# Projection-weight ring widened from six to seven slots, with load order, high/rest splitting points and next-layer prefetch in the two-layer sparse-attention step

A Trainium2 kernel in raw Bass, reviewed for correctness before it was run.

## The reference

~~~python
import math
import jax, jax.numpy as jnp
from jax import lax
import numpy as np
D_MODEL = 1024
BATCH = 1
SEQ = 512
DEPTH = 2
DEC_BATCH = 8
DEC_SEQ = 1
PAST_LEN = 256
PAGE_SIZE = 128
N_META = 16
D_MIX = D_MODEL
HEAD_DIM = 64
D_A = D_MIX // 2
N_HEADS_A = D_A // HEAD_DIM
ROPE_THETA = 500000.0
N_IDX_HEADS = 8
D_IDX = 32
TOPK_MAX = 256
Q_BLOCK = 128
D_B = D_MIX // 4
POOL_WINDOWS = (2, 4, 8, 16)
N_POOL_GROUPS = 4
POOL_GROUP = D_B // N_POOL_GROUPS
POOL_STATE = 16 - 1
D_C = D_MIX - D_A - D_B
CONV_WIDTH = 31
CONV_STATE = CONV_WIDTH - 1
EPS = 1e-6
IN_SPLITS = (D_A, D_A, D_A, D_A, N_IDX_HEADS * D_IDX, N_IDX_HEADS, D_IDX, D_B, D_B, D_C, D_C, D_C)
N_IN = 4 * D_A + N_IDX_HEADS * D_IDX + N_IDX_HEADS + D_IDX + 2 * D_B + 3 * D_C
kernel_name = 'hybrid_dsa_pool_conformer_step'
def rms_norm(x, g):
    xf = x.astype(jnp.float32)
    y = xf * lax.rsqrt(jnp.mean(xf * xf, axis=-1, keepdims=True) + EPS)
    return (y * g.astype(jnp.float32)).astype(x.dtype)
def layer_norm(x, g, b):
    xf = x.astype(jnp.float32)
    mu = jnp.mean(xf, axis=-1, keepdims=True)
    xc = xf - mu
    var = jnp.mean(xc * xc, axis=-1, keepdims=True)
    y = xc * lax.rsqrt(var + EPS) * g.astype(jnp.float32) + b.astype(jnp.float32)
    return y.astype(x.dtype)
def partial_rope(x, pos):
    rot = x.shape[-1] // 4
    half = rot // 2
    inv = ROPE_THETA ** (-(jnp.arange(half, dtype=jnp.float32) / half))
    ang = pos.astype(jnp.float32)[:, None] * inv[None, :]
    cos = jnp.cos(ang)[None, :, None, :]
    sin = jnp.sin(ang)[None, :, None, :]
    x1 = x[..., :half].astype(jnp.float32)
    x2 = x[..., half:rot].astype(jnp.float32)
    r = jnp.concatenate([x1 * cos - x2 * sin, x2 * cos + x1 * sin], axis=-1).astype(x.dtype)
    return jnp.concatenate([r, x[..., rot:]], axis=-1)
def split_columns(z):
    parts, start = [], 0
    for width in IN_SPLITS:
        parts.append(z[..., start:start + width])
        start += width
    return parts
def project(x, pos, norm_g_l, w_in_l, q_norm_g_l, k_norm_g_l):
    b, t = x.shape[0], x.shape[1]
    h = rms_norm(x, norm_g_l)
    z = jnp.einsum('btd,dn->btn', h, w_in_l)
    q, k, v, ga, qi, wi, ki, ub, gb, cv, cg, gc = split_columns(z)
    q = partial_rope(rms_norm(q.reshape(b, t, N_HEADS_A, HEAD_DIM), q_norm_g_l), pos)
    k = partial_rope(rms_norm(k.reshape(b, t, N_HEADS_A, HEAD_DIM), k_norm_g_l), pos)
    v = v.reshape(b, t, N_HEADS_A, HEAD_DIM)
    qi = partial_rope(qi.reshape(b, t, N_IDX_HEADS, D_IDX), pos)
    ki = partial_rope(ki[:, :, None, :], pos)[:, :, 0]
    uc = cv * jax.nn.sigmoid(cg)
    return q, k, v, ga, qi, wi, ki, ub, gb, uc, gc
def indexer_scores(qi, wi, ki):
    dots = jnp.einsum('bqhd,bsd->bqhs', qi, ki).astype(jnp.float32) * (D_IDX ** -0.5)
    w = wi.astype(jnp.float32) * (N_IDX_HEADS ** -0.5)
    return jnp.einsum('bqh,bqhs->bqs', w, jax.nn.relu(dots))
def gathered_attention(q, k_sel, v_sel, valid):
    s = jnp.einsum('bqhd,bqkhd->bqhk', q, k_sel).astype(jnp.float32) * (HEAD_DIM ** -0.5)
    s = jnp.where(valid[:, :, None, :], s, -jnp.inf)
    p = jax.nn.softmax(s, axis=-1)
    return jnp.einsum('bqhk,bqkhd->bqhd', p.astype(v_sel.dtype), v_sel)
def prompt_sparse_attention(q, k, v, qi, wi, ki, top_k):
    b, t = q.shape[0], q.shape[1]
    n_blk = -(-t // Q_BLOCK)
    pad = n_blk * Q_BLOCK - t
    def blocks(a):
        a = jnp.pad(a, [(0, 0), (0, pad)] + [(0, 0)] * (a.ndim - 2))
        return jnp.swapaxes(a.reshape((b, n_blk, Q_BLOCK) + a.shape[2:]), 0, 1)
    key_pos = jnp.arange(t, dtype=jnp.int32)
    def one_block(args):
        i, q_b, qi_b, wi_b = args
        q_pos = i * Q_BLOCK + jnp.arange(Q_BLOCK, dtype=jnp.int32)
        sc = indexer_scores(qi_b, wi_b, ki)
        adm = key_pos[None, :] <= q_pos[:, None]
        sc = jnp.where(adm[None], sc, -jnp.inf)
        _, idx = lax.top_k(sc, top_k)
        valid = idx <= q_pos[None, :, None]
        k_sel = jax.vmap(lambda kk, ii: kk[ii])(k, idx)
        v_sel = jax.vmap(lambda vv, ii: vv[ii])(v, idx)
        return gathered_attention(q_b, k_sel, v_sel, valid)
    o = lax.map(one_block, (jnp.arange(n_blk, dtype=jnp.int32), blocks(q), blocks(qi), blocks(wi)))
    o = jnp.swapaxes(o, 0, 1).reshape(b, n_blk * Q_BLOCK, N_HEADS_A, HEAD_DIM)[:, :t]
    return o.reshape(b, t, D_A)
def sample_sparse_attention(q, k_new, v_new, qi, wi, ki_new, cache_k_l, cache_v_l, cache_ki_l, page_table, top_k):
    db, ts = q.shape[0], q.shape[1]
    ki_past = cache_ki_l[page_table].reshape(db, PAST_LEN, D_IDX)
    ki_all = jnp.concatenate([ki_past, ki_new], axis=1)
    sc = indexer_scores(qi, wi, ki_all)
    q_pos = PAST_LEN + jnp.arange(ts, dtype=jnp.int32)
    key_pos = jnp.arange(PAST_LEN + ts, dtype=jnp.int32)
    sc = jnp.where((key_pos[None, :] <= q_pos[:, None])[None], sc, -jnp.inf)
    _, idx = lax.top_k(sc, top_k)
    valid = idx <= q_pos[None, :, None]
    in_past = idx < PAST_LEN
    pidx = jnp.minimum(idx, PAST_LEN - 1)
    phys = jax.vmap(lambda pt, ii: pt[ii])(page_table, pidx // PAGE_SIZE)
    off = pidx % PAGE_SIZE
    nidx = jnp.clip(idx - PAST_LEN, 0, ts - 1)
    k_sel = jnp.where(in_past[..., None, None], cache_k_l[phys, off],
                      jax.vmap(lambda kk, ii: kk[ii])(k_new, nidx))
    v_sel = jnp.where(in_past[..., None, None], cache_v_l[phys, off],
                      jax.vmap(lambda vv, ii: vv[ii])(v_new, nidx))
    o = gathered_attention(q, k_sel, v_sel, valid)
    return o.reshape(db, ts, D_A)
def pool_branch(u, prev, pos, w_groups, scale):
    b, t = u.shape[0], u.shape[1]
    p = prev.shape[1]
    ext = jnp.concatenate([prev, u], axis=1)
    cs = jnp.pad(jnp.cumsum(ext.astype(jnp.float32), axis=1), ((0, 0), (1, 0), (0, 0)))
    upto = cs[:, p + 1:p + 1 + t]
    groups = []
    for g, win in enumerate(POOL_WINDOWS):
        lo, hi = g * POOL_GROUP, (g + 1) * POOL_GROUP
        before = cs[:, p + 1 - win:p + 1 - win + t, lo:hi]
        cnt = jnp.minimum(pos + 1, win).astype(jnp.float32)[None, :, None]
        groups.append((upto[..., lo:hi] - before) / cnt - u[..., lo:hi].astype(jnp.float32))
    d = jnp.stack(groups, axis=2).astype(u.dtype)
    y = jnp.einsum('btgi,gio->btgo', d, w_groups).reshape(b, t, D_B)
    return y * scale, ext[:, -POOL_STATE:]
def conv_branch(u, prev, w, bias, g, beta):
    ext = jnp.concatenate([prev, u], axis=1)
    y = lax.conv_general_dilated(ext, w[:, None, :], window_strides=(1,), padding='VALID',
                                 dimension_numbers=('NWC', 'WIO', 'NWC'), feature_group_count=D_C)
    y = jax.nn.silu(layer_norm(y + bias, g, beta))
    return y, ext[:, -CONV_STATE:]
def merge_groups(att, ga, pool, gb, conv, gc, w_out_l):
    y = jnp.concatenate([att * jax.nn.silu(ga), pool * jax.nn.silu(gb), conv * jax.nn.silu(gc)], axis=-1)
    return jnp.einsum('btm,md->btd', y, w_out_l)
def setup_inputs(seed: int = 0) -> dict:
    key = jax.random.key(seed)
    ks = jax.random.split(key, 20)
    n_pages = PAST_LEN // PAGE_SIZE
    n_used = DEC_BATCH * n_pages
    n_phys = n_used + n_used // 4
    f32 = jnp.float32
    nrm = lambda k, shape, s: jax.random.normal(k, shape, f32) * s
    page_table = jax.random.permutation(ks[0], n_phys)[:n_used].reshape(DEC_BATCH, n_pages).astype(jnp.int32)
    return {
        'x_prompt': nrm(ks[1], (BATCH, SEQ, D_MODEL), 1.0),
        'x_sample': nrm(ks[2], (DEC_BATCH, DEC_SEQ, D_MODEL), 1.0),
        'cache_k': nrm(ks[3], (DEPTH, n_phys, PAGE_SIZE, N_HEADS_A, HEAD_DIM), 1.0),
        'cache_v': nrm(ks[4], (DEPTH, n_phys, PAGE_SIZE, N_HEADS_A, HEAD_DIM), 1.0),
        'cache_kidx': nrm(ks[5], (DEPTH, n_phys, PAGE_SIZE, D_IDX), 1.0),
        'state_pool': nrm(ks[6], (DEPTH, DEC_BATCH, POOL_STATE, D_B), 1.0),
        'state_conv': nrm(ks[7], (DEPTH, DEC_BATCH, CONV_STATE, D_C), 1.0),
        'page_table': page_table,
        'meta_tokens': nrm(ks[8], (N_META, D_MODEL), 1.0),
        'norm_g': 1.0 + nrm(ks[9], (DEPTH, D_MODEL), 0.02),
        'w_in': nrm(ks[10], (DEPTH, D_MODEL, N_IN), D_MODEL ** -0.5),
        'q_norm_g': 1.0 + nrm(ks[11], (DEPTH, HEAD_DIM), 0.02),
        'k_norm_g': 1.0 + nrm(ks[12], (DEPTH, HEAD_DIM), 0.02),
        'pool_w': nrm(ks[13], (DEPTH, N_POOL_GROUPS, POOL_GROUP, POOL_GROUP), POOL_GROUP ** -0.5),
        'pool_scale': 1.0 + nrm(ks[14], (DEPTH, D_B), 0.02),
        'conv_w': nrm(ks[15], (DEPTH, CONV_WIDTH, D_C), CONV_WIDTH ** -0.5),
        'conv_b': nrm(ks[16], (DEPTH, D_C), 0.02),
        'conv_norm_g': 1.0 + nrm(ks[17], (DEPTH, D_C), 0.02),
        'conv_norm_b': nrm(ks[18], (DEPTH, D_C), 0.02),
        'w_out': nrm(ks[19], (DEPTH, D_MIX, D_MODEL), D_MIX ** -0.5),
    }
def reference(x_prompt, x_sample, cache_k, cache_v, cache_kidx, state_pool, state_conv, page_table,
              meta_tokens, norm_g, w_in, q_norm_g, k_norm_g, pool_w, pool_scale,
              conv_w, conv_b, conv_norm_g, conv_norm_b, w_out):
    b = x_prompt.shape[0]
    t = SEQ + N_META
    meta = jnp.broadcast_to(meta_tokens[None].astype(x_prompt.dtype), (b, N_META, D_MODEL))
    hp = jnp.concatenate([meta, x_prompt], axis=1)
    hs = x_sample
    pos_p = jnp.arange(t, dtype=jnp.int32)
    pos_s = PAST_LEN + jnp.arange(DEC_SEQ, dtype=jnp.int32)
    topk_p = min(TOPK_MAX, t // 4)
    topk_s = min(TOPK_MAX, (PAST_LEN + DEC_SEQ) // 4)
    kp, vp, kip, plp, cvp = [], [], [], [], []
    kss, vss, kis, pls, cvs = [], [], [], [], []
    for l in range(DEPTH):
        q, k, v, ga, qi, wi, ki, ub, gb, uc, gc = project(hp, pos_p, norm_g[l], w_in[l], q_norm_g[l], k_norm_g[l])
        att = prompt_sparse_attention(q, k, v, qi, wi, ki, topk_p)
        pool, pool_st = pool_branch(ub, jnp.zeros((b, POOL_STATE, D_B), ub.dtype), pos_p, pool_w[l], pool_scale[l])
        conv, conv_st = conv_branch(uc, jnp.zeros((b, CONV_STATE, D_C), uc.dtype), conv_w[l], conv_b[l],
                                    conv_norm_g[l], conv_norm_b[l])
        hp = hp + merge_groups(att, ga, pool, gb, conv, gc, w_out[l])
        kp.append(k); vp.append(v); kip.append(ki); plp.append(pool_st); cvp.append(conv_st)
        q, k, v, ga, qi, wi, ki, ub, gb, uc, gc = project(hs, pos_s, norm_g[l], w_in[l], q_norm_g[l], k_norm_g[l])
        att = sample_sparse_attention(q, k, v, qi, wi, ki, cache_k[l], cache_v[l], cache_kidx[l], page_table, topk_s)
        pool, pool_st = pool_branch(ub, state_pool[l], pos_s, pool_w[l], pool_scale[l])
        conv, conv_st = conv_branch(uc, state_conv[l], conv_w[l], conv_b[l], conv_norm_g[l], conv_norm_b[l])
        hs = hs + merge_groups(att, ga, pool, gb, conv, gc, w_out[l])
        kss.append(k); vss.append(v); kis.append(ki); pls.append(pool_st); cvs.append(conv_st)
    y_prompt = hp[:, N_META:]
    y_sample = hs
    new_k_prompt = jnp.stack(kp, axis=0)
    new_v_prompt = jnp.stack(vp, axis=0)
    new_kidx_prompt = jnp.stack(kip, axis=0)
    new_pool_prompt = jnp.stack(plp, axis=0)
    new_conv_prompt = jnp.stack(cvp, axis=0)
    new_k_sample = jnp.stack(kss, axis=0)
    new_v_sample = jnp.stack(vss, axis=0)
    new_kidx_sample = jnp.stack(kis, axis=0)
    new_pool_sample = jnp.stack(pls, axis=0)
    new_conv_sample = jnp.stack(cvs, axis=0)
    return (y_prompt, y_sample, new_k_prompt, new_v_prompt, new_kidx_prompt, new_pool_prompt, new_conv_prompt,
            new_k_sample, new_v_sample, new_kidx_sample, new_pool_sample, new_conv_sample)
_drawn_inputs = setup_inputs
def setup_inputs(seed=0):
    import zlib
    import numpy as np
    out = dict(_drawn_inputs(seed))
    spreads = {}
    factors = {'q_norm_g': 8.0,
     'k_norm_g': 3.055,
     'pool_scale': 5.687,
     'conv_b': 5.561,
     'conv_norm_g': 7.799,
     'conv_norm_b': 16.023}
    for name, (base, spread) in spreads.items():
        noise = np.random.default_rng([zlib.crc32(name.encode()), seed]).standard_normal(out[name].shape)
        drawn = base * np.exp(spread * noise) if base else spread * noise
        out[name] = __import__('jax').numpy.asarray(drawn.astype(out[name].dtype))
    for name, factor in factors.items():
        out[name] = (out[name] * factor).astype(out[name].dtype)
    return out
~~~

## The kernel before

This version passed the check below.

Parts that the change does not touch are left out, as marked.

~~~python
from contextlib import ExitStack
import numpy as np
import concourse.bass as bass
from concourse import mybir
F32 = mybir.dt.float32
F32R = mybir.dt.float32r
I32 = mybir.dt.int32
ALU = mybir.AluOpType
ACT = mybir.ActivationFunctionType
AX = mybir.AxisListType
D_MODEL, SEQ, N_META, DEPTH = 1024, 512, 16, 2
N_SAMPLE, PAST, PAGE = 8, 256, 128
N_PAGES = PAST // PAGE
HEADS, HD = 8, 64
IH, ID = 8, 32
TOPK_P, TOPK_S = 132, 64
THETA = 500000.0
EPS = 1e-6
WINDOWS = (2, 4, 8, 16)
POOL_STATE, CONV_STATE, CONV_W = 15, 30, 31
D_B = D_C = 256
NTOK = SEQ + N_META
TOK = NTOK + N_SAMPLE
HALF = TOK // 2
KC = D_MODEL // 128
START = [0, 16, 144, 272, 400]
ROWS = [16, 128, 128, 128, 128]
NT = len(START)
XCOL = [0, 24, 152, 280, 408]
ROWS_P = [N_SAMPLE + N_META, 128, 128, 128, 128]
XT = N_SAMPLE + TOK
SKIP = [N_SAMPLE, 0, 0, 0, 0]
MAXR = 128
SR = 128
WIDTH = [START[i] + ROWS[i] for i in range(NT)]
LN_ROWS = [128, 128, 128, 128, TOK - 512]
SENT = (-TOPK_P) % 8
ROUNDS = (TOPK_P + SENT) // 8
NEG, GONE, CUT, BIG = -1e30, -3e38, -2e38, 3e38
C_Q, C_K, C_V, C_GA, C_I, C_UB, C_GB, C_CV, C_GC = 0, 512, 1024, 1536, 2048, 2344, 2600, 2856, 3368
GROUPS = [("cv", C_CV, 256, 4), ("cg", C_CV + 256, 256, 4), ("idx", C_I, 296, 2), ("k", C_K, 512, 2), ("q", C_Q, 512, 2),
          ("v", C_V, 512, 2), ("ub", C_UB, 256, 4), ("gb", C_GB, 256, 4), ("gc", C_GC, 256, 4), ("ga0", C_GA, 256, 4),
          ("ga1", C_GA + 256, 256, 4)]
G = {name: g for g, (name, _, _, _) in enumerate(GROUPS)}
SLOTS_OF = [KC // per for _, _, _, per in GROUPS]
FIRST = [sum(SLOTS_OF[:g]) for g in range(len(GROUPS) + 1)]
LOADS = [(g, q) for g in range(len(GROUPS)) for q in range(SLOTS_OF[g])] + [(len(GROUPS) + g, q) for g in range(2) for q in range(2)]
LOAD_OF = {x: m for m, x in enumerate(LOADS)}
W_SLOTS = 6
def slot(m):
    return m % W_SLOTS if m < FIRST[-1] else m - FIRST[-1] + W_SLOTS - 4
AHEAD = SLOTS_OF[0]
BEFORE = [max([x for x in range(m) if slot(x) == slot(m)], default=None) for m in range(len(LOADS))]
NTH = [1 + sum(1 for x in range(AHEAD, m) if slot(x) == slot(m)) for m in range(len(LOADS))]
REST_ON_POOL = [FIRST[G["q"]], FIRST[G["q"]] + 1, FIRST[G["v"]], FIRST[G["v"]] + 1] + list(range(FIRST[G["ub"]], FIRST[-1]))
PIPE = 5
def plan():
    fill = [("ub", m, h) for m in (0, 1) for h in range(2)] + [("mean", 0, 0), ("mean", 0, 1), ("ub", 2, 0), ("ub", 2, 1),
            ("lnsum", 0, 0), ("ub", 3, 0), ("ub", 3, 1), ("gc", 0, 0), ("lnrow", 0, 0), ("lnrow", 0, 1), ("gc", 0, 1),
            ("gc", 1, 0), ("gc", 1, 1)] + [("ga", m, h) for m in range(4) for h in range(2)]
    steps = [[] for _ in range(NT * HEADS + PIPE)]
    free = [n for n in range(30) if n < 8 or n % 4 != 1 or n == 29]
    for n, u in zip(free, fill):
        steps[n].append(u)
    assert len(free) >= len(fill)
    steps[30] += [("pool", m, h) for m in range(2) for h in range(2)]
    for n, m in zip((31, 32, 33, 34, 35, 36, 37, 38), range(KC)):
# ... lines 68 to 74 left out
PLAN = plan()
OUT_PART = [(0, HALF), (HALF, START[4]), (START[4], TOK)]
CONV_ORDER = [("conv", m, h) for m, h in ((0, 0), (1, 0), (0, 1), (1, 1), (2, 0), (2, 1), (3, 0), (3, 1))]
EARLY = (CONV_ORDER
         + [("idx", i, 0) for i in range(NT)]
         + [(n, i, 0) for n in ("k", "q", "v") for i in range(NT)])
UNITS = EARLY + [u for step in PLAN for u in step] + [("out", m, 2) for m in range(KC)]
NUM = {u: n for n, u in enumerate(UNITS)}
ON_ACT = ("idx", "k", "v", "q", "lnrow", "meta", "turn")
LAST_UNIT = [("conv", 1, 1), ("conv", 3, 1), ("idx", 4, 0), ("k", 4, 0), ("q", 4, 0), ("v", 4, 0), ("ub", 1, 1), ("ub", 3, 1),
             ("gc", 1, 1), ("ga", 1, 1), ("ga", 3, 1)]
OUT_UNITS = [("out", m, h) for h in range(3) for m in range(KC)]
Y_SPANS = [(XCOL[i], 128) for i in range(1, NT)] + [(0 + TOK, N_SAMPLE)]
Y_TURNS = [(0, 0), (0, 1), (1, 0), (1, 1), (2, 0), (2, 1), (3, 0), (4, 0), (3, 1), (4, 1)]
Y_NEEDS = [4, 8, 12, 16, 12, 16, 20, 20, 24, 24]
Y_AFTER = [0, 0, 1, 1, 2, 2, 5, 5, 7, 7]
PIECES = [(i, h, a, b) for pair in ((1, 2), (3, 4)) for h in range(IH) for i in pair
          for a, b in ([(0, WIDTH[i])] if WIDTH[i] <= 512 else [(0, WIDTH[i] // 2), (WIDTH[i] // 2, WIDTH[i])])]
ITEMS = [(i, h) for i in range(NT) for h in range(HEADS)]
K_ID, K_ROT, K_CNT, K_WIN, K_E, K_ET, K_TRI = 0, 128, 128 + 48 * NT, 160 + 48 * NT, 162 + 48 * NT, 226 + 48 * NT, 234 + 48 * NT
K_END = K_TRI + MAXR
ACC_END = len(PIECES) + 4
GATES = [(u, {"ub": 2, "gc": 6, "ga": 0}[u[0]] + u[1]) for step in PLAN for u in step
         if u[0] in ("gc", "ga") or u[0] == "ub" and u[1] >= 2]
GATE_OF = {u: g for g, (u, _) in enumerate(GATES)}
IX_K, IX_Q = 4, 4
HIGH_AT = {1: 22, 2: 23, 3: 24, 4: 25, 7: 26, 8: 27, 13: 28, 14: 29}
REST_J = (3, 7)
TAPS_IDX, TAPS_K, TAPS_Q = 8, (3, 3, 3, 3, 3), (2, 2, 2, 1, 1)
NO_ROUND = (7, 9, 10, 12, 16, 18, 20)
ROUNDS_EARLY = 3
CONV_END, PD_END, LN_END = 2 * CONV_W + 6, 14, 7
SD = {"isc": 3, "logit_in": 29, "negmax": 31, "etp": 34}
SX = {"pool_diff": 9, "pool_diff2": 10, "ln_diag": 12, "ln_mul": 16, "ln_tanh": 17, "pages": 18, "swish": 20, "index": 26,
# ... lines 109 to 144 left out
def program(nc, a, o):
    ctx = ExitStack()
    with ctx:
        def sb(name, *shape, dt=F32):
            return ctx.enter_context(nc.sbuf_tensor(name, list(shape), dt))
        def ps(name, *shape):
            return ctx.enter_context(nc.psum_tensor(name, list(shape), F32))
        stages = []
        def stage(name, step=1):
            stages.append(Stage(ctx.enter_context(nc.semaphore(name)), step))
# ... lines 155 to 168 left out
        with nc.sbuf_tensor("x_lo", [128, KC, XT], F32R) as x_lo:
# ... lines 170 to 172 left out
        with nc.sbuf_tensor("W_r", [128, W_SLOTS, 4, 512], F32R) as W_r:
            pass
        W = sb("W", 128, W_SLOTS, 4, 512)
        kT = sb("kT", 128, 4, TOK)
        qT = sb("qT", 128, 4, TOK)
        V = sb("V", 128, NT, 512)
# ... lines 179 to 200 left out
        KV = sb("KV", 128, 4, 512)
# ... lines 202 to 249 left out
        R = ps("R", 128, 4, 512)
        A = ps("A", 128, 4, 512)
# ... lines 252 to 280 left out
        pre_x = [queue(f"x{i}_loaded") for i in range(NT)]
        pre_w = [queue(f"first_w{m}_loaded") for m in range(AHEAD)]
        pre_ones, pre_turned, pre_hi, pre_kept = stage("ones_set"), stage("x_turned"), stage("x_high"), stage("x_rest")
        pre_par_t, pre_par_k, pre_half, pre_sq = stage("params_turned"), stage("params_kept"), stage("params_half"), stage("x_sumsq")
# ... lines 285 to 336 left out
        def first_vector(dve):
# ... lines 338 to 350 left out
            pre_half.did(dve.tensor_scalar(prm_half[:, :, :], params[:, :, 8:16], 0.5, None, ALU.mult))
            for m in range(AHEAD):
                dve.wait_ge(*pre_w_hi.at(4 * m + 4))
                split_rest(dve, 0, m, pre_w_lo)
            x_rest(3)
            x_rest(4)
        def first_scalar(act):
# ... lines 358 to 370 left out
            act.wait_ge(*pre_par_k.at(DEPTH))
            for m in range(AHEAD):
                act.wait_ge(*pre_w[m].at(16))
                split_high(act, 0, m, pre_w_hi)
# ... lines 375 to 383 left out
        pre_w_hi, pre_w_lo = stage("first_w_high"), stage("first_w_rest")
        w_in_s = [queue(f"w_loaded{s}") for s in range(W_SLOTS)]
        gam_s, pw_s, kic_s, state_s = queue("gamma_loaded"), queue("pool_w_loaded"), queue("kidx_loaded"), queue("states_loaded")
        zero_s = stage("pool_w_zeroed")
# ... lines 388 to 428 left out
        def wait_split(eng, l, m):
            on_pool = sum(1 for x in REST_ON_POOL if x <= m)
            if m < AHEAD:
                eng.wait_ge(*(next_lo.at(0) if l else pre_w_lo.at(4 * m + 4)))
                return
            if m in REST_ON_POOL:
                eng.wait_ge(*lo2_s.at(on_pool))
            else:
                eng.wait_ge(*lo_s.at(m + 1 - AHEAD - on_pool))
        def bank(u):
            return (NUM[u] + 2) % 4 if NUM[u] < len(EARLY) else NUM[u] % 2
# ... lines 440 to 445 left out
        NUM_D = {u: n for u, (s, n) in ev_of.items() if s is evD}
        EVS_D = len(NUM_D)
# ... lines 448 to 456 left out
        def sync_layer(sp, l):
            z_dram, qkv_dram = a["z_rows"], a["qkv_rows"]
            if l == 0:
                sp.wait_ge(*pre_table.at(16))
                pages.extend(sp.value_load(table[0:1, n:n + 1], min_val=0, max_val=a["cache_k"].shape[1] - 1)
                             for n in range(N_SAMPLE * N_PAGES))
            def w_load(m):
                g, q = LOADS[m]
                if BEFORE[m] is not None:
# ... lines 466 to 468 left out
                    else:
                        sp.wait_ge(*free_s.at(sum(1 for x in LOADS[:BEFORE[m] + 1] if x[0] < len(GROUPS) and x[1] < SLOTS_OF[x[0]] - 1)))
                if g < len(GROUPS):
                    src, dst = w_source(l, m), w_raw(m)
                else:
                    src = dr(l, "w_out").rearrange("a (k p) n -> p (a k) n", p=128)[:, 4 * q:4 * q + 4, 512 * (g - len(GROUPS)):][:, :, 0:512]
                    dst = W[:, slot(m), :, :]
                w_in_s[slot(m)].did(sp.dma_start(dst, src))
            def kv_load(n):
                name = "cache_k" if n < 16 else "cache_v"
                if 4 <= n < 20:
                    sp.wait_ge(*kr_s.at(n - 3))
                elif n >= 20:
                    sp.wait_ge(*spv_s.at(n - 19))
                src = a[name][l:l + 1, bass.ds(pages[n % 16], 1)].rearrange("a b p h d -> (a b p) (h d)")
                kv_s[n % 4].did(sp.dma_start(KV[:, n % 4, :], src))
            def store(dst, src):
                store_s.did(sp.dma_start(dst, src))
            def w_first():
                for m in range(AHEAD, 6):
                    if l and m < 4:
                        sp.wait_ge(*unit_s.at(NUM["out", 3, 2] + 1 - len(UNITS)))
                    elif l:
                        sp.wait_ge(*unit_s.at(0))
                    w_load(m)
            if l == 0:
                w_first()
            else:
                sp.wait_ge(*kz_s.at(0))
                sp.wait_ge(*ixp_s.at(0))
                sp.wait_ge(*evD.at(NUM_D["pool", 1, 1] - EVS_D))
            gam_s.did(sp.dma_start(gam[:, 0, :], dr(l, "k_norm_g").broadcast_to([128, HD])))
            gam_s.did(sp.dma_start(gam[:, 1, :], dr(l, "q_norm_g").broadcast_to([128, HD])))
            sc = dr(l, "state_conv").rearrange("a (g b) j c -> (a g) (b j) c", g=2)
            for g in range(2):
                state_s.did(sp.dma_start(st_in[0:120, g, :], sc[g]))
            state_s.did(sp.dma_start(stp_in[0:120, :], dr(l, "state_pool").rearrange("a b j c -> (a b j) c")))
            store(dr(l, "new_conv_sample")[:, :, 0:CONV_STATE - 1, :], dr(l, "state_conv")[:, :, 1:CONV_STATE, :])
            store(dr(l, "new_pool_sample")[:, :, 0:POOL_STATE - 1, :], dr(l, "state_pool")[:, :, 1:POOL_STATE, :])
            sp.wait_ge(*zero_s.at(0 if l else 1))
            for g in range(4):
                lo = 64 * (g % 2)
                pw_s.did(sp.dma_start(pwb[lo:lo + 64, g // 2, lo:lo + 64], dr(l, "pool_w")[:, g].rearrange("a i o -> (a i) o")))
            if l:
                w_first()
            w_load(6)
            w_load(7)
            for n in range(N_SAMPLE * N_PAGES):
                kic_s.did(sp.dma_start(kic[:, n // N_PAGES, n % N_PAGES, :],
                                       a["cache_kidx"][l:l + 1, bass.ds(pages[n], 1)].rearrange("a b p d -> (a b p) d")))
            if l:
                sp.wait_ge(*spv_s.at(0))
            for n in range(4):
                kv_load(n)
            for m in range(8, 14):
                w_load(m)
            for i in range(NT):
                sp.wait_ge(*idxz_s.at(i + 1))
                kx_s.did(sp.dma_start(dr(l, "new_kidx_prompt").rearrange("a b t d -> (a b t) d")[START[i]:START[i] + ROWS[i]],
                             zi[SKIP[i]:ROWS_P[i], i, 256:288]))
            kx_s.did(sp.dma_start(dr(l, "new_kidx_sample").rearrange("a b t d -> (a b t) d"), zi[0:8, 0, 256:288]))
            row_z.did(sp.dma_start(z_dram, zi[0:8, 0, :]))
            def k_store(i):
                sp.wait_ge(*kz_s.at(i + 1))
                out_s[i % 3].did(sp.dma_start(dr(l, "new_k_prompt").rearrange("a b t h d -> (a b t) (h d)")[START[i]:START[i] + ROWS[i]],
                             kz[SKIP[i]:ROWS_P[i], i % 3, :]))
                if i == 0:
                    out_s[0].did(sp.dma_start(dr(l, "new_k_sample").rearrange("a b t h d -> (a b t) (h d)"), kz[0:8, 0, :]))
                    row_k.did(sp.dma_start(qkv_dram[1], kz[0:8, 0, :]))
            for i in range(2):
                k_store(i)
            for m in range(14, 18):
                w_load(m)
            for i in range(2, NT):
                k_store(i)
            sp.wait_ge(*kz_s.at(NT + 1))
            row_q.did(sp.dma_start(qkv_dram[0], kz[0:8, NT % 3, :]))
            for m in range(18, 22):
                w_load(m)
            def v_store(i):
                wait_evac(sp, ("v", i, 0))
                store(dr(l, "new_v_prompt").rearrange("a b t h d -> (a b t) (h d)")[START[i]:START[i] + ROWS[i]], V[SKIP[i]:ROWS_P[i], i, :])
                if i == 0:
                    sp.wait_ge(*vz_s.at(0 if l else 1))
                    for h in range(HEADS):
                        vm_s.did(sp.dma_start(Vm[16 * h:16 * h + 16, HD * h:HD * h + HD], V[8:24, 0, HD * h:HD * h + HD]))
                    store(dr(l, "new_v_sample").rearrange("a b t h d -> (a b t) (h d)"), V[0:8, 0, :])
                    row_v.did(sp.dma_start(qkv_dram[2], V[0:8, 0, :]))
            for i in range(4):
                v_store(i)
            for m in range(22, 26):
                w_load(m)
            v_store(4)
            w_load(26)
            w_load(27)
            sp.wait_ge(*nst_k.at(4))
            new_cp = dr(l, "new_conv_prompt").rearrange("a b j c -> (a b j) c")
            new_pp = dr(l, "new_pool_prompt").rearrange("a b j c -> (a b j) c")
            store(new_cp, conv_new[0:CONV_STATE, 0:256])
            store(dr(l, "new_conv_sample")[:, :, CONV_STATE - 1, :].rearrange("a b c -> (a b) c"), conv_new[0:8, 256:512])
            store(new_pp, pool_new[0:POOL_STATE, 0:256])
            store(dr(l, "new_pool_sample")[:, :, POOL_STATE - 1, :].rearrange("a b c -> (a b) c"), pool_new[0:8, 256:512])
            w_load(28)
            w_load(29)
            sp.wait_ge(*row_q.at(16))
            sp.wait_ge(*row_z.at(16))
            sp.wait_ge(*kx_s.at(96))
            sp.wait_ge(*acc_s.at(ACC_END))
            sp.wait_ge(*kqt_s.at(2 * NT))
            wbc_s.did(sp.dma_start(wbc.rearrange("p (b h) -> p b h", b=8), z_dram[:, 384:392].unsqueeze(0).broadcast_to([128, 8, 8])))
            sp.wait_ge(*pd_s.at(PD_END))
            def spread(b):
# ... lines 581 to 598 left out
            for m in range(30, 34):
                w_load(m)
            if l + 1 < DEPTH:
                wait_unit(sp, LAST_UNIT[G["gc"]])
                for m in range(AHEAD):
                    next_w.did(sp.dma_start(w_raw(m), w_source(l + 1, m)))
            for n in range(16, 32):
# ... lines 606 to 615 left out
        def pool_layer(pool, l):
# ... lines 617 to 624 left out
            misc0.did(pool.memset(ubx[:, :, 0:POOL_STATE], 0.0))
            def rest(m):
                pool.wait_ge(*hi_s.at(m + 1 - AHEAD))
                lo2_s.did(pool.tensor_tensor(w_raw(m, W_r), w_raw(m), w_high(m, W_r).bitcast(F32), ALU.subtract))
            if l == 0:
# ... lines 630 to 670 left out
            for n in range(2 * NT):
                if n in (0, 6):
                    for m in (12, 13) if n == 0 else (16, 17):
                        rest(m)
                kq_tile(n)
            for m in range(20, 24):
                rest(m)
            pool.wait_ge(*st_k.at(2))
            pool.wait_ge(*cv_s.at(4))
# ... lines 680 to 689 left out
            for m in (24, 25):
                rest(m)
            wait_evac(pool, ("lnsum", 0, 0))
            lnp_s.did(pool.tensor_tensor(lnr[:, 0:4], lnv[:, 0:4], pow_e[:, 0:4], ALU.pow))
            r = LN_ROWS[4]
            lnp_s.did(pool.tensor_tensor(lnr[0:r, 4:5], lnv[0:r, 4:5], pow_e[0:r, 4:5], ALU.pow))
            for m in (26, 27):
                rest(m)
            pool.wait_ge(*kic_s.at(256))
            pool.wait_ge(*pd_s.at(PD_END))
            prod = ixp.rearrange("p (g h d) -> p g h d", g=2, h=IH)
            for b in range(8):
                if b == 1:
                    for m in (28, 29):
                        rest(m)
                pool.wait_ge(*ibb_s[b % 2].at(16 * (b // 2 + 1)))
                if b:
# ... lines 707 to 723 left out
        def scalar_layer(act, l):
            prm, prm_h = params[:, l, :], prm_half[:, l, :]
            def copy(out, in_, scale=1.0):
                return act.activation(out, in_, ACT.Copy, scale=scale)
            def high(m):
                g, q = LOADS[m]
                per = GROUPS[g][3]
# ... lines 731 to 741 left out
            for m in range(2, 6):
                high(m)
            act.wait_ge(*rinv_s.at(1))
            def idx_evac(i):
# ... lines 746 to 754 left out
            def half_tanh(c):
                wait_evac(act, ("conv", 2 + c, 1))
                tanh_s.did(act.activation(bufB[:, c, 0:TOK], bufB[:, c, 0:TOK], ACT.Tanh, scale=0.5))
            high(6)
            high(7)
            act.wait_ge(*st_t.at(1))
            st_k.did(copy(uxs[:, :, :, 0:CONV_STATE], A[:, 0, 0:480].rearrange("p (c b j) -> p c b j", c=2, b=8)))
# ... lines 762 to 764 left out
            for i in range(NT):
# ... lines 766 to 768 left out
                if i == 2:
                    high(8)
                    high(9)
            for i in range(NT):
                act.wait_ge(*idxt_s.at(i + 1))
# ... lines 774 to 796 left out
            def relu(p):
                i, h, lo, hi = PIECES[p]
                act.wait_ge(*ix_s.at(p + 1))
                if p >= 2:
                    act.wait_ge(*acc_s.at(p - 1 if p - 1 <= 16 else p + 1))
                rel_s.did(act.activation(rel[0:ROWS[i], p % 2, 0:hi - lo], A[0:ROWS[i], p % 2, 0:hi - lo], ACT.Relu,
                                         scale=1.0 / 16))
            high(10)
            high(11)
            p = 0
            for i in range(NT):
                for _ in range(IX_K):
                    relu(p)
                    p += 1
                kq_evac(i)
                if i == 0:
                    high(12)
                    high(13)
                if i == 4:
                    high(14)
                    high(15)
                if i >= 2:
                    kq_keep(i - 2)
            for i in range(NT):
                for _ in range(IX_Q):
                    relu(p)
                    p += 1
                kq_evac(NT + i)
                if i == 1:
                    high(16)
                    high(17)
                if i == 4:
                    high(18)
                    high(19)
                kq_keep(3 + i)
            for i in range(NT):
                wait_unit(act, ("v", i, 0))
                evA.did(copy(V[0:ROWS_P[i], i, :], R[0:ROWS_P[i], bank(("v", i, 0)), :], rinv[0:ROWS_P[i], i:i + 1]))
                if i < 2:
                    kq_keep(8 + i)
                if i in (2, 3):
                    high(18 + i)
            def gate_tanh(g):
                u = GATES[g]
                wait_evac(act, u[0])
                if g >= 2:
                    act.wait_ge(*gate_s.at(g - 1))
                gt_s.did(act.activation(gt[:, g % 2, :], yT[:, u[1], HALF * u[0][2]:HALF * u[0][2] + HALF], ACT.Tanh, scale=0.5))
            def new_state(dst, rows, n):
                act.wait_ge(*nst_t.at(n))
                nst_k.did(copy(dst[0:rows, 0:256], A[0:rows, 3, 0:256]))
                nst_k.did(copy(dst[0:8, 256:512], A[0:8, 3, 256:512]))
            def square(u):
                if l + 1 < DEPTH:
                    _, m, h = u
                    q, (lo, hi) = OUT_UNITS.index(u), OUT_PART[h]
                    act.wait_ge(*res_s.at(3 * q + 1))
                    if m > 2 or m and h:
                        act.wait_ge(*sa_s.at(7 * h + (m - 2 if m > 2 else 1 - m)))
                    dst = sqt[:, m % 2, 0:hi - lo] if m else row[:, N_SAMPLE + lo:N_SAMPLE + hi]
# ... lines 857 to 862 left out
            for n in range(len(ITEMS) + PIPE):
                if n < len(ITEMS):
# ... lines 865 to 867 left out
                    if n >= HEADS + 2:
                        act.wait_ge(*T_s.at(n - HEADS - 1))
                    if i >= 2 and h == 0:
                        act.wait_ge(*rec_s.at(i - 1))
                        wait_unit(act, ("meta", i - 2, 0))
# ... lines 873 to 878 left out
                if HEADS + 2 <= n < len(ITEMS) + 2:
# ... lines 880 to 884 left out
                    PTk_s.did(copy(pT[:, m % 2, 0:i * MAXR], A[:, m % 2, 0:i * MAXR]))
                if n == SX["ahead"] and l + 1 < DEPTH:
                    act.wait_ge(*next_w.at(16 * AHEAD))
                    for m in range(AHEAD):
                        split_high(act, l + 1, m, next_hi)
                if n in HIGH_AT:
                    high(HIGH_AT[n])
                if n == 5:
                    new_state(pool_new, POOL_STATE, 2)
# ... lines 894 to 936 left out
        def tensor_layer(pe, l):
            def turn(out, in_, k):
                return pe.transpose(out, in_, ident[0:k, 0:k])
            def open_unit(u):
                old = [v for v in UNITS[:NUM[u]] if bank(v) == bank(u)]
                if old:
                    wait_evac(pe, old[-1])
                elif l and bank(u) < 2:
                    pe.wait_ge(*evD.at(0))
                return bank(u)
            def chunks(g):
                per = GROUPS[g][3]
                for kc in range(KC):
# ... lines 950 to 952 left out
                    yield (kc, w_high(m, W_r)[:, kc % per, :], w_raw(m, W_r)[:, kc % per, :],
                           kc % per == per - 1 and kc < KC - 1)
            def unit_tm(u, name, first_dots=None):
                i, k = u[1], open_unit(u)
# ... lines 957 to 959 left out
                for kc, hi, lo, more in chunks(g):
# ... lines 961 to 963 left out
                    m = pe.matmul(out, x_lo[:, kc, rows], hi, start=False, stop=(kc == KC - 1))
                    if more and u == LAST_UNIT[g]:
                        free_s.did(m)
                    if kc == KC - 1:
                        unit_s.did(m)
                    if first_dots is not None and kc % 2:
                        dots(first_dots + kc // 2)
            def unit_fm(u, name, col):
                k, g = open_unit(u), G[name]
                toks = slice(N_SAMPLE + HALF * u[2], N_SAMPLE + HALF * u[2] + HALF)
                for kc, hi, lo, more in chunks(g):
# ... lines 975 to 977 left out
                    m = pe.matmul(out, lo[:, cols], x_hi[:, kc, toks], start=False, stop=(kc == KC - 1))
                    if more and u == LAST_UNIT[g]:
                        free_s.did(m)
                unit_s.did(m)
# ... lines 982 to 1126 left out
            def unit(u):
# ... lines 1128 to 1136 left out
                elif kind == "mean":
# ... lines 1138 to 1142 left out
                    unit_s.did(x)
                elif kind == "lnsum":
                    k = open_unit(u)
                    pe.wait_ge(*lnsq_s.at(1))
# ... lines 1147 to 1150 left out
                    unit_s.did(x)
                elif kind == "lnrow":
                    k = open_unit(u)
                    pe.wait_ge(*lnd_s.at(NT))
# ... lines 1155 to 1158 left out
                    unit_s.did(x)
                elif kind == "pool":
                    k = open_unit(u)
                    pe.wait_ge(*pw_s.at(64))
                    lo = POOL_STATE + HALF * h
                    unit_s.did(pe.matmul(R[:, k, 0:HALF], pwb[:, m, :], bufA[:, m, lo:lo + HALF], start=True, stop=True))
                elif kind == "turn":
                    k = open_unit(u)
                    pe.wait_ge(*on_s.at(m + 1))
# ... lines 1168 to 1177 left out
            for n in range(len(ITEMS) + PIPE):
# ... lines 1179 to 1211 left out
                if HEADS + 2 <= n < len(ITEMS) + 2:
                    turn_probs(n - 2)
                if n >= 9 and n % HEADS == 1:
                    turn_meta((n - 9) // HEADS)
                if HEADS + 3 <= n < len(ITEMS) + 3:
                    weigh(n - 3)
                if n >= 10 and n % HEADS == 2:
                    weigh_meta((n - 10) // HEADS)
                for u in PLAN[n]:
                    if u[0] == "turn":
                        unit(u)
                if SX["pv"] <= n < SX["pv"] + 8:
# ... lines 1224 to 1232 left out
                    for g in range(2):
                        page = 16 + 2 * b + g
                        pe.wait_ge(*kv_s[page % 4].at(16 * (page // 4 + 1)))
                        for c in range(4):
                            m = pe.matmul(acc[:, 16 * c + 2 * b:16 * c + 2 * b + 2], KV[:, page % 4, 128 * c:128 * c + 128],
                                          pts[:, g, 8 * b + 2 * c:8 * b + 2 * c + 2], start=False,
                                          stop=(page == 31 and c == 3), skip_group_check=True)
                        spv_s.did(m)
            pe.wait_ge(*y_s.at(3))
# ... lines 1242 to 1248 left out
        def vector_layer(dve, l):
            def stt(out, a0, s, a1, op0=ALU.mult, op1=ALU.mult):
                return dve.scalar_tensor_tensor(out=out, in0=a0, scalar=s, in1=a1, op0=op0, op1=op1)
            prm, prm_h = params[:, l, :], prm_half[:, l, :]
            def rest(m):
                g, q = LOADS[m]
                per = GROUPS[g][3]
                dve.wait_ge(*hi_s.at(m + 1 - AHEAD))
                for j in range(per):
                    x = stt(w_raw(m, W_r)[:, j, :], w_raw(m)[:, j, :], prm[:, per * q + j:per * q + j + 1],
# ... lines 1259 to 1271 left out
            for m in range(2, 6):
                rest(m)
            dve.wait_ge(*row_s.at(3))
            dve.wait_ge(*st_t.at(2))
# ... lines 1276 to 1341 left out
            for u in CONV_ORDER:
# ... lines 1343 to 1349 left out
                if (m, h) == (1, 1):
                    rest(6)
                    rest(7)
            dve.wait_ge(*st_k.at(2))
            conv_in(0)
            conv_in(1)
            for j in range(TAPS_IDX):
                tap(j)
                if j == REST_J[0]:
                    rest(8)
                    rest(9)
                if j == REST_J[1]:
                    rest(10)
                    rest(11)
            j = TAPS_IDX
            for i in range(NT):
                for x in range(IX_K):
                    piece(p)
                    p += 1
                    if x < TAPS_K[i]:
                        tap(j)
                        j += 1
                kq_sum(i)
            rest(14)
            rest(15)
            for i in range(NT):
                for x in range(IX_Q):
                    piece(p)
                    p += 1
                    if x < TAPS_Q[i]:
                        tap(j)
                        j += 1
                kq_sum(NT + i)
                if i < 4:
                    topk_round((1, 2))
            rest(18)
            rest(19)
            topk_round((1, 2))
            assert j == CONV_W and p == len(PIECES) and acc_s.n == ACC_END
            for c in range(2):
                taps = prm[:, 16 + CONV_W * c:16 + CONV_W * (c + 1)].unsqueeze(1).broadcast_to([128, N_SAMPLE, CONV_W])
                tmp = gt[:, c, 0:N_SAMPLE * CONV_W].rearrange("p (b j) -> p b j", b=N_SAMPLE)
                conv_s.did(dve.tensor_tensor(tmp, uxs[:, c, :, :], taps, ALU.mult))
            topk_round((1, 2))
            for c in range(2):
                tmp = gt[:, c, 0:N_SAMPLE * CONV_W].rearrange("p (b j) -> p b j", b=N_SAMPLE)
                dve.wait_ge(*conv_s.at(2 * CONV_W + 1 + c))
                conv_s.did(dve.reduce_sum(wsum[:, c, :], tmp, AX.X))
            topk_round((1, 2))
            for c in range(2):
                dve.wait_ge(*conv_s.at(2 * CONV_W + 3 + c))
                conv_s.did(dve.tensor_scalar(cc[:, c, NTOK:TOK], wsum[:, c, :], prm[:, 10 + c:11 + c], None, ALU.add))
            for _ in range(NT + 2, ROUNDS):
                topk_round((1, 2))
# ... lines 1404 to 1406 left out
            def more_topk(n):
                if rounds[0] < ROUNDS and n not in NO_ROUND:
                    topk_round((3, 4))
                    rounds[0] += 1
# ... lines 1411 to 1420 left out
            def take(u):
                kind, m, h = u
                src = R[:, bank(u), 0:HALF]
                if u in GATE_OF:
                    gate_in(u, GATES[GATE_OF[u]][1])
                elif kind == "ub":
                    wait_unit(dve, u)
                    if h == 0:
                        evD.did(dve.tensor_tensor(ubx[:, m, POOL_STATE:POOL_STATE + HALF], src, row[:, tok(0)], ALU.mult))
                    else:
                        k = NTOK - HALF
                        dve.tensor_tensor(ubx[:, m, POOL_STATE + HALF:POOL_STATE + NTOK], src[:, 0:k], row[:, HALF:NTOK], ALU.mult)
                        evD.did(dve.tensor_tensor(ubs[:, m, :, POOL_STATE], src[:, k:HALF], row[:, NTOK:TOK], ALU.mult))
                elif kind == "mean":
                    wait_unit(dve, u)
                    dve.wait_ge(*conv_s.at(conv_s.n))
                    evD.did(stt(cc[:, :, tok(h)], src.unsqueeze(1).broadcast_to([128, 2, HALF]), -1.0 / D_C,
                                cc[:, :, tok(h)], ALU.mult, ALU.add))
                elif kind == "lnsum":
                    wait_unit(dve, u)
                    dve.tensor_scalar(lnv[:, 0:4], R[:, bank(u), 0:4], 1.0 / D_C, EPS, ALU.mult, ALU.add)
                    r = LN_ROWS[4]
                    evD.did(dve.tensor_scalar(lnv[0:r, 4:5], R[0:r, bank(u), 4:5], 1.0 / D_C, EPS, ALU.mult, ALU.add))
                elif kind == "pool":
                    wait_unit(dve, u)
                    dst = yT[:, 4 + m, tok(h)]
                    evD.did(stt(dst, src, prm_h[:, m:m + 1], dst))
                elif kind == "out":
                    wait_unit(dve, u)
                    lo, hi = OUT_PART[h]
# ... lines 1451 to 1471 left out
            def pool_differences(k):
                dve.wait_ge(*ps_s.at(4))
                first = slice(POOL_STATE, 2 * POOL_STATE)
                rest = slice(2 * POOL_STATE, POOL_STATE + NTOK)
                for half, src in [((slice(0, 64), bufA), (slice(64, 128), bufB))[k]]:
                    cnt = cst[half, K_CNT:K_CNT + 32].rearrange("p (c t) -> p c t", c=2)[:, :, 0:POOL_STATE]
                    pd_s.did(dve.tensor_tensor(bufA[half, :, first], src[half, :, first], cnt, ALU.mult))
                    for c in range(2):
                        pd_s.did(stt(bufA[half, c, rest], src[half, c, rest], cst[half, K_WIN + c:K_WIN + c + 1],
                                     ubx[half, c, rest], ALU.mult, ALU.subtract))
                    dve.wait_ge(*pd_s.at(pd_s.n - 2))
                    pd_s.did(dve.tensor_tensor(bufA[half, :, first], bufA[half, :, first], ubx[half, :, first], ALU.subtract))
# ... lines 1484 to 1499 left out
            def swish(step):
                for c in range(2):
                    if step == 0:
                        dve.wait_ge(*lth_s.at(c + 1))
                        ln_s.did(dve.tensor_scalar(cc[:, c, :], cc[:, c, :], prm[:, 12 + c:13 + c], prm[:, 14 + c:15 + c], ALU.mult, ALU.add))
                    elif step == 1:
                        dve.wait_ge(*ln_s.at(2 + c))
                        ln_s.did(stt(qkT[:, c, :], qkT[:, c, :], 1.0, cc[:, c, :], ALU.add))
# ... lines 1508 to 1524 left out
            for n in range(len(ITEMS) + PIPE + 1):
                if n < len(ITEMS):
# ... lines 1527 to 1535 left out
                    ttr_s.did(dve.tensor_tensor_reduce(out=sb_scores[0:r, n % 2, 0:w], in0=Rf[0:r, lo:lo + w], in1=b,
                                                       scale=-0.125, scalar=BIG, op0=ALU.add, op1=ALU.min,
                                                       accum_out=mn[0:r, n % 2:n % 2 + 1]))
                if n and PLAN[n - 1] and PLAN[n - 1][0] in GATE_OF:
                    gate(GATE_OF[PLAN[n - 1][0]])
                more_topk(n)
# ... lines 1542 to 1599 left out
                if n == SX["norm"]:
# ... lines 1601 to 1603 left out
                    sd(lambda: dve.tensor_scalar(etp, ET8, pn[:, 256:257], None, ALU.mult), "etp")
                if n == SX["ahead"] + 1 and l + 1 < DEPTH:
                    dve.wait_ge(*next_hi.at(4 * AHEAD))
                    for m in range(AHEAD):
                        split_rest(dve, l + 1, m, next_lo)
                if n == SX["gate"]:
# ... lines 1610 to 1615 left out
                if n < len(PLAN):
                    for u in PLAN[n]:
                        if u[0] not in ON_ACT:
                            take(u)
                if n >= 10 and (n - 10) % 8 == 0:
                    i = (n - 10) // 8
                    r = ROWS[i]
# ... lines 1623 to 1661 left out
_INS = ["x_prompt", "x_sample", "cache_k", "cache_v", "cache_kidx", "state_pool", "state_conv", "page_table",
        "meta_tokens", "norm_g", "w_in", "q_norm_g", "k_norm_g", "pool_w", "pool_scale", "conv_w", "conv_b",
        "conv_norm_g", "conv_norm_b", "w_out"]
_OUTS = [("y_prompt", (1, SEQ, D_MODEL)), ("y_sample", (N_SAMPLE, 1, D_MODEL)),
# ... lines 1666 to 1670 left out
def kernel(**inputs):
# ... lines 1672 to 1677 left out
    for name, x in given.items():
        arrays[f"in_{name}"] = x
        a[name] = nc.dram_tensor(f"in_{name}", x.shape, mybir.dt.from_np(x.dtype), kind="ExternalInput").ap()
    for name, shape in _OUTS:
        o[name] = nc.dram_tensor(f"out_{name}", shape, F32, kind="ExternalOutput").ap()
    a["z_rows"] = nc.dram_tensor("z_rows", (N_SAMPLE, 392), F32, kind="Internal").ap()
    a["qkv_rows"] = nc.dram_tensor("qkv_rows", (3, N_SAMPLE, HEADS * HD), F32, kind="Internal").ap()
# ... lines 1685 to 1688 left out
~~~

## The change

The change gives the streamed weights a seventh SBUF slot, so each projection group can be fetched one load earlier and the split into high and rest parts is less often held up by a slot that is still in use. The sync queue's load schedule moves by one index, and `w_first` now fills slots 2 to 6. The splits of loads 14 and 18 move to earlier points on the scalar and vector engines, because their data now arrives sooner. The output-projection weights still take the last four slots, and the first two loads of the next layer still go to slots 0 and 1.

~~~diff
--- before.py
+++ after.py
@@ -45,9 +45,9 @@
 SLOTS_OF = [KC // per for _, _, _, per in GROUPS]
 FIRST = [sum(SLOTS_OF[:g]) for g in range(len(GROUPS) + 1)]
 LOADS = [(g, q) for g in range(len(GROUPS)) for q in range(SLOTS_OF[g])] + [(len(GROUPS) + g, q) for g in range(2) for q in range(2)]
 LOAD_OF = {x: m for m, x in enumerate(LOADS)}
-W_SLOTS = 6
+W_SLOTS = 7
 def slot(m):
     return m % W_SLOTS if m < FIRST[-1] else m - FIRST[-1] + W_SLOTS - 4
 AHEAD = SLOTS_OF[0]
 BEFORE = [max([x for x in range(m) if slot(x) == slot(m)], default=None) for m in range(len(LOADS))]
@@ -484,12 +484,12 @@
                 kv_s[n % 4].did(sp.dma_start(KV[:, n % 4, :], src))
             def store(dst, src):
                 store_s.did(sp.dma_start(dst, src))
             def w_first():
-                for m in range(AHEAD, 6):
-                    if l and m < 4:
+                for m in range(AHEAD, W_SLOTS):
+                    if l and AHEAD < m < 5:
                         sp.wait_ge(*unit_s.at(NUM["out", 3, 2] + 1 - len(UNITS)))
-                    elif l:
+                    elif l and m >= 5:
                         sp.wait_ge(*unit_s.at(0))
                     w_load(m)
             if l == 0:
                 w_first()
@@ -510,18 +510,18 @@
                 lo = 64 * (g % 2)
                 pw_s.did(sp.dma_start(pwb[lo:lo + 64, g // 2, lo:lo + 64], dr(l, "pool_w")[:, g].rearrange("a i o -> (a i) o")))
             if l:
                 w_first()
-            w_load(6)
             w_load(7)
+            w_load(8)
             for n in range(N_SAMPLE * N_PAGES):
                 kic_s.did(sp.dma_start(kic[:, n // N_PAGES, n % N_PAGES, :],
                                        a["cache_kidx"][l:l + 1, bass.ds(pages[n], 1)].rearrange("a b p d -> (a b p) d")))
             if l:
                 sp.wait_ge(*spv_s.at(0))
             for n in range(4):
                 kv_load(n)
-            for m in range(8, 14):
+            for m in range(9, 15):
                 w_load(m)
             for i in range(NT):
                 sp.wait_ge(*idxz_s.at(i + 1))
                 kx_s.did(sp.dma_start(dr(l, "new_kidx_prompt").rearrange("a b t d -> (a b t) d")[START[i]:START[i] + ROWS[i]],
@@ -536,15 +536,15 @@
                     out_s[0].did(sp.dma_start(dr(l, "new_k_sample").rearrange("a b t h d -> (a b t) (h d)"), kz[0:8, 0, :]))
                     row_k.did(sp.dma_start(qkv_dram[1], kz[0:8, 0, :]))
             for i in range(2):
                 k_store(i)
-            for m in range(14, 18):
+            for m in range(15, 19):
                 w_load(m)
             for i in range(2, NT):
                 k_store(i)
             sp.wait_ge(*kz_s.at(NT + 1))
             row_q.did(sp.dma_start(qkv_dram[0], kz[0:8, NT % 3, :]))
-            for m in range(18, 22):
+            for m in range(19, 23):
                 w_load(m)
             def v_store(i):
                 wait_evac(sp, ("v", i, 0))
                 store(dr(l, "new_v_prompt").rearrange("a b t h d -> (a b t) (h d)")[START[i]:START[i] + ROWS[i]], V[SKIP[i]:ROWS_P[i], i, :])
@@ -555,12 +555,11 @@
                     store(dr(l, "new_v_sample").rearrange("a b t h d -> (a b t) (h d)"), V[0:8, 0, :])
                     row_v.did(sp.dma_start(qkv_dram[2], V[0:8, 0, :]))
             for i in range(4):
                 v_store(i)
-            for m in range(22, 26):
+            for m in range(23, 27):
                 w_load(m)
             v_store(4)
-            w_load(26)
             w_load(27)
             sp.wait_ge(*nst_k.at(4))
             new_cp = dr(l, "new_conv_prompt").rearrange("a b j c -> (a b j) c")
             new_pp = dr(l, "new_pool_prompt").rearrange("a b j c -> (a b j) c")
@@ -811,10 +810,11 @@
                 kq_evac(i)
                 if i == 0:
                     high(12)
                     high(13)
+                if i == 2:
+                    high(14)
                 if i == 4:
-                    high(14)
                     high(15)
                 if i >= 2:
                     kq_keep(i - 2)
             for i in range(NT):
@@ -824,10 +824,11 @@
                 kq_evac(NT + i)
                 if i == 1:
                     high(16)
                     high(17)
+                if i == 3:
+                    high(18)
                 if i == 4:
-                    high(18)
                     high(19)
                 kq_keep(3 + i)
             for i in range(NT):
                 wait_unit(act, ("v", i, 0))
@@ -1369,9 +1370,10 @@
                     if x < TAPS_K[i]:
                         tap(j)
                         j += 1
                 kq_sum(i)
-            rest(14)
+                if i == 3:
+                    rest(14)
             rest(15)
             for i in range(NT):
                 for x in range(IX_Q):
                     piece(p)
@@ -1379,11 +1381,12 @@
                     if x < TAPS_Q[i]:
                         tap(j)
                         j += 1
                 kq_sum(NT + i)
+                if i == 3:
+                    rest(18)
                 if i < 4:
                     topk_round((1, 2))
-            rest(18)
             rest(19)
             topk_round((1, 2))
             assert j == CONV_W and p == len(PIECES) and acc_s.n == ACC_END
             for c in range(2):
~~~

## The check

The check is the build for the chip, then a run in the instruction-level simulator with its race detector on. The run must end, and the outputs must be finite and agree with the reference within bounds. The ways it can end:

A. it passes
B. a data race: two accesses to the same memory (SBUF, PSUM or DRAM) that nothing orders, a PSUM bank conflict among them
C. a semaphore race: a wait that different increments can meet, or an increment or clear that is not ordered with a wait and can change what the wait sees
D. deadlock or hang: instructions wait on each other for ever, whether the build finds the cycle, the simulator stops, or the run times out
E. NaN or inf turns up in an output or on the way
F. wrong values: finite, but they differ from the reference by more than the check allows
G. a read of memory that was never written or still holds another tile's data, or an access out of bounds
H. the build refuses the kernel: no space, an operand or instruction that the hardware rules do not allow, or a check of the builder such as low-precision accumulation
I. the chip stops the program with an error

## The review, before the run

The group table gives loads cv 0–1, cg 2–3, idx 4–7, k 8–11, q 12–15, v 16–19, ub 20–21, gb 22–23, gc 24–25, ga0 26–27 and ga1 28–29, with w_out at 30–33. `slot(m)` is now m % 7 below 30, and 3 to 6 for w_out.

**Ring order, loads 7–29.** `BEFORE[m]` is m − 7. The SP batches become 9–14 over 2–7, 15–18 over 8–11 (k), 19–22 over 12–15 (q) and 23–26 over 16–19 (v). These are the same predecessors at the same program points as before. Loads 27, 28 and 29 wait on 20, 21 and 22, all in ub or gb and freed by step 11. The `free_s` thresholds are computed from `BEFORE`. No cycle found.

**Split order.** `hi_s` needs `high` in ascending m. The ACT order is 2–13, then 14 (i == 2), 15, 16, 17, 18 (i == 3), 19, 20, 21, then `HIGH_AT`, so it ascends. DVE does 2–11, 14, 15, 18, 19, which matches `lo_s.at(m + 1 - AHEAD - on_pool)`. `rest(14)` after `kq_sum(3)` needs `high(14)`, which ACT issues after `kq_evac(2)`. `rest(18)` needs `high(18)` after `kq_evac(NT + 3)`. Loads 14 and 18 are free by then (idx(4,0), k(4,0)). Safe.

**Load counts.** `NTH` gives 1 for load 7, 4 for load 28 and 5 for load 30. There is one semaphore per slot, and a slot is reloaded only after PE has used it. Safe.

**`w_first` in layer 1.** Slots 3 and 4 hold the first half of w_out and wait for out(3,2). Slots 5 and 6 wait for `unit_s.at(0)`. Slot 2 last held load 23 (gb), long consumed. Safe.

**Space.** The new slot costs 4·512·4 = 8 KiB per partition. The full allocation list is not visible, so a refused build remains possible.

**Next-layer prefetch: least trust.** SP runs:
`for m in range(30, 34): w_load(m)`
`wait_unit(sp, LAST_UNIT[G["gc"]])`
`next_w.did(sp.dma_start(w_raw(m), w_source(l + 1, m)))` for m = 0, 1.

With six slots, 24 % 6 = 0 and 25 % 6 = 1, so slots 0 and 1 last held gc, and the gc wait named the right reader. Loads 32 and 33 also followed 28 and 29, so `w_load(33)` had already made SP wait for ga(3,1).

With seven slots, 28 % 7 = 0 and 29 % 7 = 1. Slots 0 and 1 now hold ga1, read by units ga(2,0) to ga(3,1). The w_out loads 30–33 follow 24, 25, 26 and 27, so the strongest wait among them is ga(1,1). The gc wait is earlier still.

In `plan()`, the 25 free steps give gc(1,1) step 19, ga(1,1) step 24, and the ga1 units steps 26, 27, 28 and 29. SP may therefore start layer 1's cv loads into slots 0 and 1 after step 24.

`w_raw(0)` and `w_raw(28)` are the same bytes, since both groups have 4 chunks of 256. PE reads that region as the `lo` operand of every ga1 unit. Pool's `rest(28)` and `rest(29)` wrote it in place at b == 1. Nothing visible orders the DMA write after those PE reads.

The omitted SP lines before the w_out loads would have to wait for something behind step 29. They evidently hold the `spread` calls and K-page loads up to 15. `kv_load(15)` needs `kr_s.at(12)`; pages start at step 18, so that wait should clear before ga(3,1). ACT's `split_high` at "ahead" waits only for `next_w`, so it adds no protection for the DMA.

This happens in layer 0, where `l + 1 < DEPTH`. A race detector should report a DMA write to W against PE reads of W. Without one, the ga1 gate columns could mix in cv weights.

Chances: A 6%, B 78%, C 1%, D 3%, E 1%, F 3%, G 1%, H 7%, I 0%.

Forecast: B.

## The result

The version failed with a data race.

~~~text
RaceCondition: Single-core race (core 0)
READ(W_r) without proper synchronization with prior op WRITE(W) that updates next_w_loaded to 16, but this READ only waited on next_w_loaded >= 0. The prior op is SDMA packets on HWDGE queue of SP (qSPDynamicHW) engines 0,1,2,3,4,5,6,7,8,9,10,11,12,13,14,15 (#139 on engine 0).
Prior Instruction I-665 :  SP DMACopy wait:S[unit_done]>=48 out=[dt.float32@W_set+1024:[[14336, 128], [256, 4], [1, 256]]] in=[dt.float32@in_w_in_set+3713832:[[3624, 128], [463872, 4], [1, 256]]] queue=qSPDynamicHW mode=Copy oob_is_err=True cce_op=AluOpType.bypass single_packet=False ant_dge_precooked=True  update:S[next_w_loaded]+=16
Current Instruction I-3485 :  PE Matmult out=[dt.float32@R_set:[[2048, 128], [1, 268]]] in=[dt.float32r@x_hi_set+8:[[4352, 128], [1, 268]], dt.float32r@W_r_set+1024:[[14336, 128], [1, 128]]] start_tensor_calc=False stop_tensor_calc=False tile_size=(128, 128) tile_position=(0, 0) 
~~~

## The repair

A later version passed the same check. Against the failing version:

~~~diff
--- before.py
+++ after.py
@@ -592,19 +592,19 @@
                     sp.wait_ge(*row_v.at(16))
                     rows_s.did(sp.dma_start(rows8.rearrange("b (a n) -> b a n", a=3), qkv_dram.rearrange("a b n -> b a n")))
                     rows_s.did(sp.dma_start(zis, z_dram))
                 spread(b + 2)
                 kv_load(2 * b + 4)
                 kv_load(2 * b + 5)
             for m in range(30, 34):
                 w_load(m)
             if l + 1 < DEPTH:
-                wait_unit(sp, LAST_UNIT[G["gc"]])
+                wait_unit(sp, LAST_UNIT[G["ga1"]])
                 for m in range(AHEAD):
                     next_w.did(sp.dma_start(w_raw(m), w_source(l + 1, m)))
             for n in range(16, 32):
                 kv_load(n)
         def finish_sync(sp):
             for n, (t, g) in enumerate(Y_TURNS):
                 c0, r = Y_SPANS[t]
                 sp.wait_ge(*y_kept(n))
                 dst = (o["y_prompt"].rearrange("b t d -> (b t) d")[128 * t:128 * t + 128] if t < 4
~~~

## Why

**The fault.** `W_SLOTS = 7` changes which load lives in slots 0 and 1 at the end of a layer, and one hand-written wait was left naming the old tenant. The wait stands before the next-layer prefetch in `sync_layer`:

`wait_unit(sp, LAST_UNIT[G["gc"]])`
`next_w.did(sp.dma_start(w_raw(m), w_source(l + 1, m)))`

With six slots, loads 24 and 25 (gc) fall in slots 0 and 1, since 24 % 6 = 0 and 25 % 6 = 1. With seven, 28 % 7 = 0 and 29 % 7 = 1, so those slots now end the layer holding ga1. Its readers are the units ga(2,0), ga(2,1), ga(3,0) and ga(3,1). In `plan()` they take steps 26 to 29, while gc(1,1) takes step 19.

The six-slot version had a second protection. Load 33 went to slot 5 after load 29, so SP already stood behind ga1 before it reached the gc wait. With seven slots, loads 30 to 33 follow 24 to 27, and the latest unit there is ga(1,1), at step 24. The branch that waits for a group's last load is left out, so this second point is inferred.

**The message.** The prior instruction writes `W_set+1024` with a row of 14336 = 7·4·512, so it lies in slot 0 (2048 elements). Its source offset is 3713832 = 1024·3624 + 2856, which is layer 1, column `C_CV`: the prefetch with m = 0. The wait printed on it is `unit_done` >= 48. That fits gc(1,1) in layer 0, although the full unit count depends on lines left out.

The current instruction reads `W_r_set+1024` with 128 columns against `x_hi_set+8`. That is chunk kc = 0 and token half 0, with output in bank 0. Among the loads in slot 0, only load 28 fits:
- Loads 7 and 14 belong to token-major groups.
- Load 21 covers kc 4 to 7.
- Load 0's half-0 units, conv(0,0) and conv(1,0), use banks 2 and 3.

The reader is therefore ga(2,0), in the matmul `m = pe.matmul(out, lo[:, cols], x_hi[:, kc, toks], ...)`. It is in layer 0, because layer 1's readers come after the `next_lo` wait.

The message lists the write as the prior operation. PE had not waited on `next_w_loaded`, and the DMA had not waited for ga(2,0), so neither order was enforced. The order the computation needs is read, then write.

**The repair.** The single changed line makes SP wait for `LAST_UNIT[G["ga1"]]`, which is ga(3,1). PE runs its units in order and `unit_s.did(m)` is attached to the unit's last matmul, so every ga1 read of slots 0 and 1 is finished. Pool's `rest(28)` and `rest(29)` are covered too, because PE consumes what they write. ACT's `split_high` for layer 1 waits on `next_w`, so its writes to the high half of the slot are covered as well. This is a cure, since the missing order now exists.

The rest of the widening is unchanged between the failing and passing versions: the shifted batches, `w_first`, and the moved `high`/`rest` calls. None of it caused this failure.

**Not settled.** What values the failing version would have produced is not shown, nor whether Pool's `rest(28)` also conflicted with the DMA. The later prefetch's effect on speed is also not shown.

## On a chip

Yes, it could do harm there: the DMA could put layer 1's cv weights over ga1 weights still being read, giving finite, timing-dependent errors in the second half of the attention gate. This rests on the code and on the Trainium skill, "Trainium Architecture — The Big Picture", which says that engines synchronise only through semaphores and that unsynced access to the same memory is a real hazard. No chip run is shown.

## The review in hindsight

The review was right in letter and in place. The deciding step was to recompute the last tenant of each reused slot instead of trusting the existing wait: "With seven slots, 28 % 7 = 0 and 29 % 7 = 1. Slots 0 and 1 now hold ga1". It then set this against the step numbers from `plan()` (gc(1,1) at 19, ga1 at 26 to 29). It also checked whether another wait on SP already covered the gap, and found that `w_load(33)` now reaches only ga(1,1).

One link was an estimate: that the K-page waits in the lines left out "should clear before ga(3,1)". The code that raises `kr_s` is left out, so this was a judgement and not something read from the code. The run supports it, since the detector found no order between the two accesses.

## What to carry to other kernels

When a ring changes size, recompute the last tenant of every slot and check each hand-written wait that names a tenant. Waits derived from the slot function (`BEFORE`, `NTH`) move by themselves; a wait on a named group does not. Check also which earlier waits on the same queue were giving order by accident, because a new slot mapping can remove them as well.
